# A change to a kernel

A Trainium2 kernel in raw Bass. Each change is traced through the code before it is run; then its result is given, and at the end why.

## The inputs

From the reference program:

~~~python
D_MODEL = 1024
BATCH = 1
SEQ = 512
DEPTH = 1
CHUNK = 64
N_MEM = 256
EPS = 1e-6
NEG_INF = -1e30
N_NORMS = 6
BRANCH_DIM = D_MODEL // 2
N_BRANCH = 3
HEAD_DIM = 64
A_Q_HEADS = BRANCH_DIM // HEAD_DIM
A_KV_HEADS = 2
A_GROUP = A_Q_HEADS // A_KV_HEADS
A_Q_DIM = A_Q_HEADS * HEAD_DIM
A_KV_DIM = A_KV_HEADS * HEAD_DIM
WINDOW = 128
WINDOW_CHUNKS = WINDOW // CHUNK
ATT_BLOCK = 128
SGU_CHUNK = 128
SGU_GROUPS = 4
SGU_DIM = BRANCH_DIM
SGU_GROUP_DIM = SGU_DIM // SGU_GROUPS
POOL_WINDOWS = (2, 4, 8, 16)
POOL_GROUPS = 4
POOL_DIM = BRANCH_DIM
POOL_GROUP_DIM = POOL_DIM // POOL_GROUPS
IN_SIZES = (A_Q_DIM, A_KV_DIM, A_KV_DIM, SGU_DIM, SGU_DIM, POOL_DIM, N_BRANCH * D_MODEL)
IN_DIM = A_Q_DIM + 2 * A_KV_DIM + 2 * SGU_DIM + POOL_DIM + N_BRANCH * D_MODEL
MEM_HEADS = 4
MEM_HEAD_DIM = 128
MEM_DIM = MEM_HEADS * MEM_HEAD_DIM
D_FF = 4 * D_MODEL
MLA_HEADS = 8
MLA_Q_RANK = 384
MLA_KV_RANK = 256
MLA_NOPE_DIM = 64
MLA_ROPE_DIM = 32
MLA_V_DIM = 64
FOX_HEADS = 8
def setup_inputs(seed=0):
    out = dict(first_inputs(seed))
    for name, value in second_inputs(seed + 1).items():
        if name != "x":
            out[name + "_2"] = value
    return out
def setup_inputs(seed=0):
    import zlib
    import numpy as np
    out = dict(_drawn_inputs(seed))
    spreads = {}
    factors = {'attn_sinks': 8.0,
     'b_ada_2': 8.0,
     'norm1_g_2': 8.0,
     'mla_qa_g_2': 8.0,
     'mla_kva_g_2': 8.0,
     'w_uq_2': 4.902,
     'mla_q_g_2': 8.0,
     'mla_k_g_2': 8.0,
     'fox_q_g_2': 8.0,
     'fox_k_g_2': 8.0,
     'b_f_2': 4.184,
     'norm2_g_2': 8.0}
    for name, (base, spread) in spreads.items():
        noise = np.random.default_rng([zlib.crc32(name.encode()), seed]).standard_normal(out[name].shape)
        drawn = base * np.exp(spread * noise) if base else spread * noise
        out[name] = __import__('jax').numpy.asarray(drawn.astype(out[name].dtype))
    for name, factor in factors.items():
        out[name] = (out[name] * factor).astype(out[name].dtype)
    return out
~~~

## The kernel

This version passes the check below. Parts that the changes do not touch are left out, as marked.

~~~python
import math
from contextlib import ExitStack
import numpy as np
import concourse.bass as bass
from concourse import mybir
F32 = mybir.dt.float32
U32 = mybir.dt.uint32
I32 = mybir.dt.int32
ALU = mybir.AluOpType
ACT = mybir.ActivationFunctionType
AX_X = mybir.AxisListType.X
P = 128
SEQ = 512
NT = SEQ // P
HALVES = 2
TH = NT // HALVES
W = TH * P
D = 1024
KB = D // P
N_MEM = 256
EPS = 1e-6
FAR = 1e30
FF_BLOCKS = 32
CH = 1024
RING = 5
ADA_RING = 8
TOPK = 16
HEADS = 8
N_KEYS = 128
QK = 96
FQK = 66
ROPE_HALF = 16
POOL_PAD = 16
CW = W + POOL_PAD
ROWS_PER_TILE = HEADS * TOPK
HALF_ROWS = TH * ROWS_PER_TILE
N_ROWS_ALL = NT * ROWS_PER_TILE
U_BUFS = 8
V_BUFS = 8
PH = 2
PAIR = PH * TOPK
# ... lines 42 to 48 stand in the diff
N_CG = P // CG
PER_HEAD = TOPK // N_CG
PER_PAIR = PH * PER_HEAD
WIDE = N_CG * P
U_MORE, V_MORE = 6, 8
U_WIDE, V_WIDE = HALF_ROWS + 2 * U_BUFS, HALF_ROWS
def slot_of(n, bufs, more, wide):
    m = n - wide
    if m < 0:
        return n % bufs, n // bufs
    k = m % (bufs + more)
    return k, m // (bufs + more) + (wide // bufs if k < bufs else 0)
def before_in_slot(n, bufs, more, wide):
    m = n - wide
    if m >= bufs + more:
# ... lines 64 to 72 stand in the diff
_at = 0
for _name, _n in (("c", 8), ("g0", 8), ("g1", 8), ("g2", 8), ("g3", 8), ("g4", 8), ("g5", 8),
                  ("g_mem", 8), ("pool_scale", 4), ("qa_g", 3), ("kva_g", 2), ("norm1_g", 8)):
    COLS[_name] = slice(_at, _at + _n)
    _at += _n
N_COLS = _at
ROWS = {}
_at = 0
for _name, _n in (("sinks", 8), ("b_f", 8), ("mla_q_g", QK), ("mla_k_g", QK), ("fox_q_g", 64), ("fox_k_g", 64)):
    ROWS[_name] = slice(_at, _at + _n)
    _at += _n
N_ROWS = _at
CST = {"ident": slice(0, 128), "mask_band": slice(128, 384), "mask_causal": slice(384, 896),
       "inv_freq": slice(896, 912), "iota": slice(912, 944), "tri": slice(944, 1072), "nibble": slice(1072, 1104),
       "place": slice(1104, 1112), "group": slice(1112, 1128)}
N_CST = 1128
STREAM = (("sgu_v", 4), ("pool_c", 4), ("sgu_u", 4), ("v_attn", 1), ("q_attn", 4), ("k_attn", 1),
          ("gate0", 8), ("branch0", 4), ("gate1", 8), ("branch1", 4), ("gate2", 8), ("branch2", 4),
          ("out", 8), ("kv_mem_k", 4), ("kv_mem_v", 4), ("q_mem", 4), ("o_mem", 4), ("up", 32), ("down", 32),
          ("cq_ckv", 5), ("misc", 1), ("fox_v", 4), ("uq", 3), ("ukv", 2), ("fox_q", 4), ("fox_k", 4), ("o2", 8), ("pq", 16))
N_CHUNKS = sum(n for _, n in STREAM)
FIRST_CHUNK = {}
_at = 0
for _name, _n in STREAM:
    FIRST_CHUNK[_name] = _at
    _at += _n
O2 = FIRST_CHUNK["o2"]
O2_EARLY_MM, O2_EARLY_STEPS = 12, 17
ORDER = [list(range(O2)) + [O2 + c for c in (0, 1, 4, 5, 2, 3, 6, 7, 4, 5)] + list(range(FIRST_CHUNK["pq"], N_CHUNKS)),
         [c for c in range(N_CHUNKS) if not FIRST_CHUNK["kv_mem_k"] <= c < FIRST_CHUNK["q_mem"]]]
OUTS = (("ss0", 1), ("sgu_v", 2), ("ss_mem", 1), ("pool_c", 4), ("sgu_u", 4), ("v_attn", 2), ("q_attn", 4), ("k_attn", 1), ("sp", 4), ("pooled", 4),
        ("gate0", 8), ("branch0", 8), ("gate1", 8), ("branch1", 8), ("gate2", 8), ("branch2", 8), ("out", 8), ("ss1", 1),
        ("kv_mem_k", 4), ("kv_mem_v", 2), ("q_first", 2), ("ss2", 1), ("q_mem", 2), ("o_mem", 8), ("ss3", 1), ("mod2", 2), ("mod3", 2), ("mod4", 2),
        ("up_first", 2), ("ss4", 1), ("up", 30), ("down", 8), ("ss5", 1), ("ss6", 1),
        ("cq", 5), ("misc", 2), ("ss_latent", 2), ("fox_v", 2), ("uq", 4), ("ukv", 4), ("fox_q", 2), ("fox_k", 2), ("fcum", 1),
        ("kT", 4), ("qT", 4), ("fkT", 4), ("fqT", 4), ("x_tok", 4), ("o2", 4), ("ss_next", 1), ("h2T", 4), ("pq", 32))
ONCE = ("ss0", "ss_mem", "kv_mem_k", "kv_mem_v", "mod2", "mod3", "mod4", "ss_next")
FIRST_OUTS = 2
ON_VECTOR = 3
GATES_EARLY = 6
GATES_STEPS = 18
MOD_EARLY = GATES_EARLY
MOD_MM, MOD_STEPS = 2 + 2 * KB, 8
FOX_K_EARLY = MOD_EARLY + 3
FOX_K_MM = 16
FOX_K_STEPS = 12
EARLY_OUTS = {"gate0": GATES_EARLY, "fox_k": 2}
LIN = [{}, {}]
_at = 0
for _h in range(HALVES):
    for _name, _n in OUTS:
        if _h and _name in ONCE:
            continue
        LIN[_h][_name] = _at
        _at += _n if _h else _n - EARLY_OUTS.get(_name, 0)
    LIN[_h]["end"] = _at
# ... lines 129 to 144 left out
STAGES = ("norm0", "sgu", "qkv", "band", "sp", "branch0", "branch1", "branch2", "out", "norm1", "q_mem", "mem", "o_mem",
          "norm2", "up", "down", "norm3", "cq", "lat", "fox_qk", "turn", "mla", "fturn", "fox", "o2", "h2", "pq", "end")
# ... lines 147 to 150 left out
class Steps:
    def __init__(self, eng, own):
        self.eng, self.own, self.count = eng, own, {}
    def __call__(self, ins, sem=None):
        sem = self.own if sem is None else sem
# ... lines 156 to 159 left out
class Pace:
# ... lines 161 to 163 left out
    def at(self, hf, stage, part=0.0):
        a = self.mark[hf, stage]
        b = self.mark[hf, STAGES[STAGES.index(stage) + 1]] if stage != "end" else a
        return a + part * (b - a)
    def dot(self, n):
        if n >= HALF_ROWS:
# ... lines 170 to 172 left out
    def batch(self, b):
        i = N_CG * b + N_CG - 1
        if i >= HALF_ROWS - V_HELD:
            return math.inf
        last = HALF_ROWS - 1 - V_LAG
        return self.dot(V_LAG + min(i, last)) + max(i - last, 0) * self.TAIL + self.BEHIND
class Between:
    def __init__(self, work):
        self.work, self.next = work, next(work)
    def until(self, now):
        while self.next is not None and self.next <= now:
            self.next = next(self.work, None)
    def rest(self):
        while self.next is not None:
            self.next = next(self.work, None)
def attention_plan():
# ... lines 189 to 191 left out
    for hf in range(HALVES):
        for kind, heads in (("band", 8), ("mem", 4), ("mla", 8), ("fox", 8)):
            units = []
            for tl in range(TH):
                t = TH * hf + tl
                for h in range(heads):
                    if kind == "band":
                        blocks = [tl, tl + 1] if t else [1]
                    elif kind == "mem":
# ... lines 201 to 218 left out
            plan[hf, kind] = dict(units=units, heads=heads, dv=512 // heads, end=u, ends=ends)
    return plan
def build(nc, T, out):
    plan = attention_plan()
    pace = Pace()
    with ExitStack() as ctx:
# ... lines 225 to 230 left out
        V0 = U0 + U_BUFS * D
        main = sb("main", [P, V0 + V_BUFS * D])
# ... lines 233 to 291 left out
        u_rows = region(U0, U_BUFS, D)
        v_rows = region(V0, V_BUFS, D)
        ring = sb("ring", [P, RING, CH])
        u_buf = [u_rows[:, i, :] for i in range(U_BUFS)] + [ring[:, i, :] for i in range(RING)] + [region(Z0, D)]
        v_buf = [v_rows[:, i, :] for i in range(V_BUFS)] + [region(F0 + 2048 + i * D, D) for i in range(7)] + [region(Z0 + D, D)]
# ... lines 297 to 326 left out
        mx, neg_m, row_sum, sink_e = [sm(2 * HEADS).rearrange("p (a b) -> p a b", a=2) for _ in range(4)]
# ... lines 328 to 334 left out
        ang, turns, sin_t, cos_t = [sm(NT * ROPE_HALF) for _ in range(4)]
# ... lines 336 to 342 left out
        idx_v = sb("idx_v", [P, 4, PAIR], U32)
        gate_w = sb("gate_w", [P, 2, PAIR])
        dots = sb("dots", [P, 2, PAIR])
        w_tok = sb("w_tok", [P, PAIR])
        best_v = sb("best_v", [P, PAIR])
# ... lines 348 to 369 left out
        names = ("consts_in cols_in rows_in x_in mem_in sgu_in sgu_back cnt_in ada_b_in pos_in sub_in rows_back gn2_in mem_back mla_back fox_back "
                 "vfox_back x2_back mem_saved kv_saved mla_saved rows_saved x2_saved "
                 "w_used x0_ready lin_ready lin_evacuated sq_ready sq_added rstd_ready rbc_ready h_ready mem_ready "
# ... lines 373 to 377 left out
                 "u_used gl_ready w_ready idx_turned idxT_ready w_turned wide_ready v_used y_freed y_ready stored "
                 "act_own dve_own").split()
        S = {n: sem(n) for n in names}
        w_landed = [sem(f"w_landed{i}") for i in range(RING)]
        ada_landed = [sem(f"ada_landed{i}") for i in range(ADA_RING)]
        u_landed = [sem(f"u_landed{i}") for i in range(U_BUFS + U_MORE)]
        v_landed = [sem(f"v_landed{i}") for i in range(V_BUFS + V_MORE)]
        block = ctx.enter_context(nc.Block())
        @block.sync
        def _(sp):
            w = T["w_stream"]
# ... lines 389 to 397 left out
            sp.dma_start(cols[:, :], T["cols"]).then_inc(S["cols_in"], 16)
            for hf in range(HALVES):
# ... lines 400 to 402 left out
                else:
                    weights(1, 4)
                    sp.wait_ge(S["lin_evacuated"], LIN[0]["end"])
                    sp.dma_start(region(Z0, 1024), T["sgu_rows"].to_broadcast([P, 1024])).then_inc(S["sgu_back"], 16)
                    sp.dma_start(w_pool, T["w_pool"]).then_inc(S["sgu_back"], 16)
                    sp.dma_start(w_spT, T["w_spT"]).then_inc(S["sgu_back"], 16)
                    weights(1, ORDER[1].index(FIRST_CHUNK["out"]) + RING + 1)
                    sp.wait_ge(S["lin_evacuated"], LIN[1]["out"])
# ... lines 411 to 414 left out
                    sp.wait_ge(S["lin_evacuated"], LIN[1]["down"] + KB)
# ... lines 416 to 424 left out
                    sp.wait_ge(S["av_done"], plan[1, "mla"]["end"])
                    sp.dma_start(v_mla[:, 0:TH, :], v_fox_d).then_inc(S["vfox_back"], 16)
                sp.wait_ge(S["av_done"], plan[hf, "fox"]["end"])
# ... lines 428 to 433 left out
                sp.dma_start(sub_keys, T["sub_keys"]).then_inc(S["sub_in"], 16)
                if hf == 0:
                    sp.wait_ge(S["lin_evacuated"], LIN[0]["o2"])
                    sp.dma_start(xT, T["xT"][1]).then_inc(S["x_in"], 16)
                weights(hf, pq + RING)
                if hf == 0:
                    sp.wait_ge(S["x2_ready"], 2 * TH)
                    sp.dma_start(x2_d, x_tok).then_inc(S["x2_saved"], 16)
                weights(hf, len(ORDER[hf]))
            sp.wait_ge(S["routed"], TH * HEADS)
            sp.wait_ge(S["x2_saved"], 16)
            sp.dma_start(x_back, x2_d).then_inc(S["x2_back"], 16)
            for t in range(NT):
                sp.wait_ge(S["y_ready"], t + 1)
                sp.dma_start(out[t * P:(t + 1) * P, :], x_back[:, t, :] if t < TH else x_tok[:, t - TH, :]).then_inc(S["stored"], 16)
            sp.wait_ge(S["stored"], 16 * NT)
        @block.gpsimd
        def _(gp):
            gp.memset(ones[:, :], 1.0).then_inc(S["ones_ready"], 1)
            gp.memset(eps[:, :], EPS).then_inc(S["ones_ready"], 1)
            gp.memset(w_wide[:, :], 0.0).then_inc(S["wide_zero"], 1)
            gp.memset(region(U0, 6 * D), 0.0).then_inc(S["acc_zero"], 1)
            gp.dma_start(memT, T["memT"]).then_inc(S["mem_in"], 16)
            gp.dma_start(region(Z0, 1024), T["sgu_rows"].to_broadcast([P, 1024])).then_inc(S["sgu_in"], 16)
            gp.dma_start(w_pool, T["w_pool"]).then_inc(S["sgu_in"], 16)
            gp.dma_start(w_spT, T["w_spT"]).then_inc(S["sgu_in"], 16)
            gp.dma_start(inv_cnt[:, :, :].rearrange("p a b -> p (a b)"), T["inv_cnt"].to_broadcast([P, 4 * POOL_PAD])).then_inc(S["cnt_in"], 16)
            gp.dma_start(rows[:, :], T["rows"].to_broadcast([P, N_ROWS])).then_inc(S["rows_in"], 16)
            gp.dma_start(pos_i[:, :], T["positions"]).then_inc(S["pos_in"], 16)
            gp.wait_ge(S["acc_zero"], 1)
            gp.dma_start(mod[0:1, :, :].rearrange("p a b -> p (a b)"), T["b_ada"]).then_inc(S["ada_b_in"], 16)
            for p in range(48):
                if p >= ADA_RING:
                    gp.wait_ge(S["ada_used"], p - ADA_RING + 1)
                k, s = p // 6, p % 6
                gp.dma_start(ada_ring[:, p % ADA_RING, :], T["w_ada"][k * P:(k + 1) * P, s * D:(s + 1) * D]).then_inc(ada_landed[p % ADA_RING], 16)
            gp.wait_ge(S["lin_evacuated"], LIN[0]["cq"])
            gp.dma_start(mod[:, 0, :], T["norm2_g"].to_broadcast([P, D])).then_inc(S["gn2_in"], 16)
            gp.wait_ge(S["gain2_ready"], 1)
            gp.dma_start(rows_d, mod[0:1, 2:5, :].rearrange("p a b -> p (a b)")).then_inc(S["rows_saved"], 16)
            def gather(rows_buf, table, slot, where, landed):
                gp.indirect_dma_start(rows_buf[slot], None, table,
                                      bass.IndirectOffsetOnAxis(ap=where, axis=0)).then_inc(landed[slot], 16)
            def gather_u(n):
                t, j = n // ROWS_PER_TILE, n % ROWS_PER_TILE
                if j % TOPK == 0:
                    gp.wait_ge(S["routed"], n // TOPK + 1)
# ... lines 481 to 487 stand in the diff
                    else:
                        gp.wait_ge(S["lin_evacuated"], LIN[1]["end"])
                gather(u_buf, T["peer_u"], u_slot(n)[0], idx[:, t % 2, j:j + 1], u_landed)
            def gather_v(n):
# ... lines 492 to 503 stand in the diff
                for m in range(HALF_ROWS):
                    gather_u(n0 + m)
                    for first, lag, count in ((n0 - V_HELD, HELD_FROM, V_HELD if hf else 0), (n0, V_LAG, HALF_ROWS)):
                        i = m - lag
                        if 0 <= i < count and i % N_CG == N_CG - 1:
                            for s in range(N_CG):
                                gather_v(first + i - (N_CG - 1) + s)
                for n in range(HALF_ROWS - V_LAG, HALF_ROWS - (0 if hf else V_HELD)):
                    gather_v(n0 + n)
        @block.tensor
        def _(pe):
            chunk = [0]
            release = [0]
            lin = [0]
            clock = [0.0]
            experts_now = [None]
            mm = pe.matmul
            EARLY, LATE, FIRST = 4.0, 5.0, 4.0
            def tick(us):
                clock[0] += us
                if experts_now[0] is not None:
                    experts_now[0].until(clock[0] - LATE)
            def fill():
                if experts_now[0] is not None:
                    experts_now[0].until(clock[0] + EARLY)
            def mmw(o, lhsT, rhs, **kw):
                ins = pe.matmul(o, lhsT, rhs, **kw)
                if release[0]:
                    ins.then_inc(S["w_used"], release[0])
                    release[0] = 0
                return ins
            def take():
                c = chunk[0]
                chunk[0] += 1
                pe.wait_ge(w_landed[c % RING], 16 * (c // RING + 1))
                return ring[:, c % RING, :]
            def bank():
                n = lin[0] - 3
                if n > 0:
                    pe.wait_ge(S["lin_evacuated"], n)
                lin[0] += 1
                return psum[(lin[0] - 1) % 4]
            def results(ins, n=1):
                ins.then_inc(S["lin_ready"], n)
                pace.lin += [clock[0]] * n
            def linear_fm(src, n_chunks, kb=KB, first_wait=None):
                for c in range(n_chunks):
                    w = take()
                    for m in range(KB // kb):
                        b = bank()
                        for k in range(kb):
                            if first_wait is not None and c == 0 and m == 0:
# ... lines 556 to 561 left out
            def tok_chunks(banks, src, c0, c1, n_chunks, width, kb=KB, first_wait=None):
                for c in range(c0, c1):
                    w = take()
                    for kk in range(kb // n_chunks):
                        k = c * (kb // n_chunks) + kk
                        if first_wait is not None:
# ... lines 568 to 574 left out
            def linear_tok(src, n_chunks, width, kb=KB, first_wait=None):
                banks = [bank() for _ in range(TH)]
# ... lines 577 to 579 left out
            def sums_of_added(hf, name, b=None):
                b = bank() if b is None else b
# ... lines 582 to 590 left out
            def sums(nb, first=0, sq=sqT, b=None, each=1):
                b = bank() if b is None else b
# ... lines 593 to 613 left out
            def mod_row(s):
                for half in range(2):
                    b = bank()
                    results(mm(b[:, :], ones[:, :], mod[:, s, half * 512:(half + 1) * 512], start=True, stop=True))
# ... lines 618 to 633 left out
            def mod_early():
                done = 0
                pe.wait_ge(S["ada_used"], 48)
                for half in range(2):
                    mm(early_bank[half][:, :], ones[:, :], mod[:, 5, half * 512:(half + 1) * 512], start=True, stop=True)\
# ... lines 639 to 665 left out
            def o2_early():
                done = 0
                pe.wait_ge(S["early_evacuated"], FOX_K_EARLY + TH)
                for half, tiles in ((0, range(TH)), (1, range(1))):
                    for c in range(2):
                        w = take()
                        for kk in range(2):
                            for t in tiles:
                                k = 2 * c + kk
                                mmw(o2_bank[half][t], oT[:, k, t * P:(t + 1) * P], w[:, kk * 512:(kk + 1) * 512],
# ... lines 676 to 680 left out
            def attend(hf, kind, each, q_of, k_of, v_of, early=None, total=0, steps=1):
# ... lines 682 to 684 left out
                pe.wait_ge(S["lin_evacuated"], lin[0])
# ... lines 686 to 688 left out
                for i in range(n + 6):
# ... lines 690 to 693 left out
                            pe.wait_ge(S["p_ready"], u - 1)
                        b0, nk = x["blocks"][0], len(x["blocks"]) * P
                        mm(s_bank[u % 2][:, 0:nk], q_of(x), k_of(x, b0 * P, nk), start=True, stop=True).then_inc(S["s_ready"], 1)
                        if i == 1:
                            fill()
                    if 2 <= i <= n + 1:
                        x = units[i - 2]
                        u = x["u"]
                        pe.wait_ge(S["p_ready"], u + 1)
                        turned_room(x["r"])
                        for j in range(len(x["blocks"])):
                            last = pe.transpose(pt_bank[x["r"] % 2][:, j * P:(j + 1) * P], probs[:, u % 3, j * P:(j + 1) * P], ident)
                        last.then_inc(S["pt_ready"], 1)
                    if 3 <= i <= n + 2:
                        x = units[i - 3]
                        u, g = x["u"], x["g"]
                        pe.wait_ge(S["pt_copied"], x["r"] + 1)
                        if x["h"] == 0 and g >= 1:
                            pe.wait_ge(S["o_normed"], g)
                        for j, kb_ in enumerate(x["blocks"]):
                            last = mm(o_bank[:, x["h"] * dv:(x["h"] + 1) * dv], probsT[:, u % 2, j * P:(j + 1) * P],
                                      v_of(x, kb_), start=j == 0, stop=j == len(x["blocks"]) - 1)
                        last.then_inc(S["av_done"], 1)
                    if i in ends:
                        x = ends[i]
                        pe.wait_ge(S["o_normed"], x["g"] + 1)
                        turned_room(x["ro"])
                        for j in range(4):
                            last = pe.transpose(pt_bank[x["ro"] % 2][:, j * P:(j + 1) * P], o_tok[:, j * P:(j + 1) * P], ident)
                        last.then_inc(S["pt_ready"], 1)
                    while early is not None and early_done < by_step(total, steps, i):
                        early_done = next(early)
                    tick(each)
                pe.wait_ge(S["pt_copied"], ends[max(ends)]["ro"] + 1)
            def turn_idx(k):
                pe.wait_ge(S["e_ready"], k + 1)
                if k >= 1:
                    pe.wait_ge(S["wide_ready"], PH * k)
                for h in range(PH):
                    last = mm(turn_bank[:, h * TOPK:(h + 1) * TOPK], placed_e[:, h * P:(h + 1) * P], cst[:, CST["group"]],
                              start=True, stop=True)
                last.then_inc(S["idx_turned"], 1)
            def turn_w(k):
                pe.wait_ge(S["w_ready"], k + 1)
                pe.wait_ge(S["idxT_ready"], k + 1)
                for h in range(PH):
                    last = pe.transpose(turn_bank[:, (h + 1) * P:(h + 2) * P], placed_w[:, h * P:(h + 1) * P], ident)
# ... lines 741 to 748 stand in the diff
                    pe.wait_ge(S["wide_ready"], h + 1)
                if q == 0 and t >= 1:
                    pe.wait_ge(S["y_freed"], t)
# ... lines 752 to 760 stand in the diff
                for k in range(NT * PAIRS):
                    b = PER_PAIR * k
                    if k == 0:
                        yield pace.dot(8)
                        turn_idx(0)
                        yield pace.batch(0) - 8.0
                        turn_w(0)
                    for q in range(PER_PAIR):
                        ends_half = (k + 1) % (TH * PAIRS) == 0
                        if q == (4 if ends_half else 1) and k + 1 < NT * PAIRS:
                            yield math.inf if ends_half else pace.batch(b + q) + EARLY - 1.0
                            turn_idx(k + 1)
                        if q == PER_PAIR - 1 and k + 1 < NT * PAIRS:
                            yield pace.batch(b + q)
                            turn_w(k + 1)
                        yield pace.batch(b + q) + (FIRST if (b + q) % CG == 0 else 0.0)
                        combine(b + q)
            def dense(hf):
                def mark(stage):
                    pace.mark[hf, stage] = clock[0]
                mark("norm0")
                mark("sgu")
                if hf == 0:
                    def x0_block(k):
                        pe.wait_ge(S["x0_ready"], k + 1)
                    b_sums, banks = bank(), [bank() for _ in range(TH)]
                    tok_chunks(banks, x0T, 0, 2, 4, 512, first_wait=x0_block)
                    pe.wait_ge(S["ones_ready"], 2)
                    sums_of_added(0, "x0", b_sums)
                    results(tok_chunks(banks, x0T, 2, 4, 4, 512, first_wait=x0_block), TH)
                    pe.wait_ge(S["consts_in"], 16)
                    spread()
                    sums_of_added(0, "mem")
                    linear_fm(hT, 4, first_wait=h_block)
                else:
                    linear_tok(hT, 4, 512, first_wait=h_block)
                    linear_fm(hT, 4)
                if hf == 0:
                    spread()
                linear_fm(hT, 4)
                mark("qkv")
                linear_tok(hT, 1, P)
                linear_fm(hT, 5)
                h_seen[0] += KB
                mark("band")
                pe.wait_ge(S["q_zero"], hf + 1)
                if hf:
                    pe.wait_ge(S["prev_ready"], 1)
# ... lines 809 to 826 left out
                for n, y in enumerate((yaT, uT, ycT)):
# ... lines 828 to 831 left out
                    if n == 2:
                        pe.wait_ge(S["lin_evacuated"], LIN[hf]["pooled"] + 4)
# ... lines 834 to 903 left out
                banks = [bank() for _ in range(TH)]
# ... lines 905 to 910 left out
                def linear_latent(first, nb, width):
                    ws = []
                    for half in range(2):
                        banks = [bank() for _ in range(TH)]
                        for k in range(nb):
                            if half == 0:
                                ws.append(take())
                            for t in range(TH):
                                last = mmw(banks[t][:, 0:width], cqT[:, first + k, t * P:(t + 1) * P],
                                           ws[k][:, half * width:(half + 1) * width], start=k == 0, stop=k == nb - 1)
# ... lines 921 to 974 left out
                for t in range(TH):
                    for half in range(2):
                        b = bank()
                        for j in range(4):
                            last = pe.transpose(b[:, j * P:(j + 1) * P], xT[:, half * 4 + j, t * P:(t + 1) * P], ident)
# ... lines 980 to 996 left out
                banks = [bank() for _ in range(TH)]
                if hf == 0:
                    banks[0] = o2_bank[1][0]
                def o2_last(t, k, w, first, end):
                    return mmw(banks[t][:, :], oT[:, k, t * P:(t + 1) * P], w[:, k % 2 * 512:(k % 2 + 1) * 512],
                               start=k == first, stop=k == end)
# ... lines 1003 to 1034 left out
                for t in range(TH):
                    pe.wait_ge(S["h2_ready"], TH * hf + t + 1)
                    for half in range(2):
                        b = bank()
                        for j in range(4):
                            last = pe.transpose(b[:, j * P:(j + 1) * P], h2_of(TH * hf + t)[:, (half * 4 + j) * P:(half * 4 + j + 1) * P], ident)
# ... lines 1041 to 1047 left out
                pe.wait_ge(S["lin_evacuated"], LIN[hf]["pq"])
                pe.wait_ge(S["sub_in"], 16 * (hf + 1))
                def key_scores(h):
                    pe.wait_ge(S["lin_evacuated"], LIN[hf]["pq"] + ((2, 6)[h] if h < 2 else 4 * h))
# ... lines 1052 to 1065 left out
                assert lin[0] == LIN[hf]["end"], (lin[0], LIN[hf]["end"])
                mark("end")
# ... lines 1068 to 1071 left out
        def _(ac):
# ... lines 1073 to 1079 left out
            def evac(dst, func=ACT.Copy, width=512, rows_=P, src=None, **kw):
                b = ready()
                s = b[0:rows_, 0:width] if src is None else src(b)
                ac.activation(dst, s, func, **kw).then_inc(S["lin_evacuated"], 1)
# ... lines 1084 to 1086 left out
            def squares(src_of, nb, wait=None, sq=sqT):
                for k in range(nb):
                    if wait is not None:
# ... lines 1090 to 1092 left out
            def norm_std(width, std=std, times=None):
# ... lines 1094 to 1097 left out
                if times is None:
                    ac.activation(std, b[:, 0:TH], ACT.Sqrt, scale=1.0 / width, bias=eps[:, 0:1]).then_inc(S["lin_evacuated"], 1)
                else:
                    for t in range(TH):
                        last = ac.activation(std[:, t:t + 1], b[:, t:t + 1], ACT.Sqrt, scale=times[:, t:t + 1], bias=eps[:, 0:1])
                    last.then_inc(S["lin_evacuated"], 1)
# ... lines 1104 to 1109 left out
            def mod_early():
                for half in range(2):
                    while by_step(MOD_MM, MOD_STEPS, (yield)) < half + 1:
                        pass
                    ac.wait_ge(S["early_ready"], MOD_EARLY + half + 1)
                    ac.activation(gate2[:, half * 512:(half + 1) * 512], early_bank[half][:, :], ACT.Copy).then_inc(S["early_evacuated"], 1)
# ... lines 1116 to 1136 left out
            def attend(hf, kind, dst, early=None):
                units, ends = plan[hf, kind]["units"], plan[hf, kind]["ends"]
                n = len(units)
                if early is not None:
                    next(early)
                for i in range(n + 6):
# ... lines 1143 to 1170 left out
                    if early is not None and i:
# ... lines 1172 to 1175 left out
                assert early is None, kind
# ... lines 1177 to 1180 left out
            def gelu(k):
                ac.wait_ge(S["u_used"], PAIR * (k + 1))
                ac.activation(dots[:, k % 2, :], dots[:, k % 2, :], ACT.Gelu_apprx_tanh).then_inc(S["gl_ready"], 1)
            def widen(h):
# ... lines 1185 to 1188 left out
                if h >= PH:
                    ac.wait_ge(S["v_used"], PER_HEAD * (h - PH + 1))
                lo, at_ = h % PH * WIDE, (1 + h % PH) * P
                step = P + GT
                ac.activation(w_wide[:, lo:lo + PER_HEAD * step].rearrange("p (i w) -> p i w", i=PER_HEAD)[:, :, 0:P]
                              .rearrange("p i (s c) -> p i s c", s=N_CG)[:, :, :, 0:GT],
                              turn_bank[:, at_:at_ + P].rearrange("p (s i a) -> p i s a", s=N_CG, i=PER_HEAD),
                              ACT.Copy).then_inc(S["wide_ready"], 1)
            def experts():
                for k in range(NT * PAIRS):
                    b = PER_PAIR * k
                    yield pace.dot(PAIR * k + 20)
                    gate_exp(k)
                    yield pace.dot(PAIR * k + PAIR - 1) + 12.0
# ... lines 1203 to 1211 left out
            def dense(hf):
                if hf == 0:
                    ac.dma_start(xT, T["xT"][0]).then_inc(S["x_in"], 16)
                    ac.dma_start(cst[:, :], T["cst"]).then_inc(S["consts_in"], 16)
# ... lines 1216 to 1243 left out
                for j in range(4):
                    b = ready()
                    ac.activation(q1T[0:64, j, :], b[0:64, 0:W], ACT.Copy, scale=-0.125)
                    ac.activation(q1T[64:128, 4 + j, :], b[64:128, 0:W], ACT.Copy, scale=-0.125).then_inc(S["lin_evacuated"], 1)
# ... lines 1248 to 1268 left out
                def z_evac(k, gain):
                    b = ready()
                    ac.activation(sqT[:, k, :], b[:, 0:W], ACT.Square).then_inc(S["sq_ready"], 1)
                    ac.activation(zT[:, k, :], b[:, 0:W], ACT.Copy, scale=cols[:, COLS[gain]][:, k:k + 1]).then_inc(S["lin_evacuated"], 1)
                def residual_pair(n, j, gain=None):
                    ac.wait_ge(S["x_ready"], KB // 2 * (3 * hf + n) + j + 1)
                    if gain is not None:
# ... lines 1276 to 1278 left out
                def mod_row(s):
                    for half in range(2):
                        evac(mod[:, s, half * 512:(half + 1) * 512])
# ... lines 1282 to 1292 left out
                if hf == 0:
                    for j in range(2):
                        evac(vm[:, j, :])
                    ac.wait_ge(S["lin_evacuated"], lin[0])
# ... lines 1297 to 1317 left out
                def square_hid(k):
                    ac.wait_ge(S["lin_evacuated"], out_at(LIN[hf], "up_first", "up", k) + 1)
# ... lines 1320 to 1342 left out
                for k in range(5):
# ... lines 1344 to 1346 left out
                    ac.activation(cqT[:, k, :], b[:, 0:W], ACT.Copy).then_inc(S["lin_evacuated"], 1)
# ... lines 1348 to 1362 left out
                def tok_squares(n, src, width):
                    if n >= 1:
                        ac.wait_ge(S["tok_ss"], 4 * hf + n)
                    ac.wait_ge(S["lin_evacuated"], lin[0])
# ... lines 1367 to 1372 left out
                for half in range(2):
                    for t in range(TH):
                        evac(q_tok[:, t, :, :].rearrange("p h d -> p (h d)")[:, half * 384:(half + 1) * 384], width=384)
# ... lines 1376 to 1406 left out
                if hf == 0:
                    ac.wait_ge(S["lin_evacuated"], lin[0])
# ... lines 1409 to 1417 left out
                if hf == 0:
                    ac.wait_ge(S["lin_evacuated"], lin[0])
# ... lines 1420 to 1423 left out
                for t in range(TH):
                    for half in range(2):
                        evac(x_tok[:, t, half * 512:(half + 1) * 512])
# ... lines 1427 to 1442 left out
                for t in range(TH):
                    for half in range(2):
                        evac(h2T[:, half * 4:half * 4 + 4, t * P:(t + 1) * P], src=lambda b: b[:, :].rearrange("p (a b) -> p a b", a=4))
# ... lines 1446 to 1457 left out
                assert lin[0] == LIN[hf]["end"]
            for hf in range(HALVES):
                dense(hf)
            ac.wait_ge(S["lin_evacuated"], LIN[1]["end"])
            for t in range(TH):
                for half in range(2):
                    ac.activation(psum[2 * t + half][:, :], h2_b[:, t, half * 512:(half + 1) * 512], ACT.Copy).then_inc(S["h2_copied"], 1)
            experts_now.rest()
        @block.vector
        def _(ve):
            st = Steps(ve, S["dve_own"])
            norms = [0]
            def evacuated(n):
                experts_now.until(pace.lin[n - 1])
                ve.wait_ge(S["lin_evacuated"], n)
            spreads = [0]
            def factor(sums_out, std=std, rstd=rstd, times=None):
                norms[0] += 1
                ve.wait_ge(S["lin_evacuated"], sums_out + 1)
                st(ve.reciprocal(rstd, std), None if times is not None else S["rstd_ready"])
                if times is not None:
# ... lines 1479 to 1488 left out
            def add_squares(hf, name, of):
                for k in range(KB - 1):
                    experts_now.until(pace.lin[LIN[hf][of] + k])
# ... lines 1492 to 1522 left out
            def attend(hf, kind, early=None):
# ... lines 1524 to 1527 left out
                for i in range(n + 5):
                    until(hf, kind, i / (n + 6))
                    if i < n:
# ... lines 1531 to 1541 left out
                        elif kind == "mem":
# ... lines 1543 to 1549 left out
                    if i in ends:
# ... lines 1551 to 1557 left out
                        if x["ro_prev"] is not None:
# ... lines 1559 to 1562 left out
                    if early is not None:
                        next(early, None)
                assert early is None or next(early, None) is None
# ... lines 1566 to 1571 left out
            def route(n):
# ... lines 1573 to 1576 left out
                ve.wait_ge(S["lin_evacuated"], LIN[hf]["pq"] + ks_out(h, t % TH) + 1)
# ... lines 1578 to 1608 left out
            def gather_lists(k):
                if k >= 1:
                    ve.wait_ge(S["idx_turned"], k)
                t, c = k // PAIRS, k % PAIRS * PAIR
                st(ve.tensor_tensor(spread_out(placed_e[:, :]), place_each(idx[:, t % 2, c:c + PAIR]), place_b, ALU.mult), S["e_ready"])
# ... lines 1614 to 1616 left out
            def turned_idx(k):
                ve.wait_ge(S["idx_turned"], k + 1)
                if k >= 4:
                    ve.wait_ge(S["v_used"], PER_PAIR * (k - 3))
                st(ve.tensor_copy(idx_v[:, k % 4, :], turn_bank[:, 0:PAIR]), S["idxT_ready"])
            def dot(n):
                t, j = n // ROWS_PER_TILE, n % PAIR
                slot, fills = u_slot(n)
                ve.wait_ge(u_landed[slot], 16 * (fills + 1))
                h2 = h2_of(t)
                if n >= HALF_ROWS + FROM_PSUM:
                    ve.wait_ge(S["h2_copied"], 2 * TH)
                    h2 = psum_all[:, (t - TH) * D:(t - TH + 1) * D]
                st(ve.tensor_tensor_reduce(out=u_buf[slot], in0=h2, in1=u_buf[slot], scale=1.0,
                                           scalar=0.0, op0=ALU.mult, op1=ALU.add, accum_out=dots[:, n // PAIR % 2, j:j + 1]), S["u_used"])
            def weigh(k):
                ve.wait_ge(S["gate_exp"], k + 1)
                g3 = gate_w[:, k % 2, :].rearrange("p (h s) -> p h s", h=PH)
                st(ve.reduce_sum(gsum, g3, axis=AX_X))
                st(ve.reciprocal(gsum, gsum))
                st(ve.tensor_tensor(g3, g3, gsum.unsqueeze(2).to_broadcast([P, PH, TOPK]), ALU.mult))
                ve.wait_ge(S["gl_ready"], k + 1)
                st(ve.tensor_tensor(w_tok[:, :], dots[:, k % 2, :], gate_w[:, k % 2, :], ALU.mult))
                if k >= 1:
                    ve.wait_ge(S["w_turned"], k)
                st(ve.tensor_tensor(spread_out(placed_w[:, :]), place_each(w_tok[:, :]), place_b, ALU.mult), S["w_ready"])
            def finish(t):
                ve.wait_ge(S["v_used"], CG * (t + 1))
                for half in range(2):
                    hs = slice(half * 512, (half + 1) * 512)
                    st(ve.tensor_tensor(h2_of(t)[:, hs], y_bank[half][:, :], gate2[:, hs], ALU.mult),
                       S["y_freed"] if half else None)
            def add_back(t):
                if t < TH:
                    ve.wait_ge(S["x2_back"], 16)
                x = x_back[:, t, :] if t < TH else x_tok[:, t - TH, :]
                st(ve.tensor_tensor(x, x, h2_of(t), ALU.add), S["y_ready"])
            def experts():
                for hf in range(HALVES):
                    n0, r0, k0 = hf * HALF_ROWS, hf * TH * HEADS, hf * TH * PAIRS
                    yield pace.dot(n0) - 12.0
                    for r in (r0, r0 + 1):
                        for _ in route(r):
                            yield pace.dot(n0)
                    gather_lists(k0)
                    routing = None
                    for n in range(n0, n0 + HALF_ROWS):
                        k, j = n // PAIR, n % PAIR
                        yield pace.dot(n)
                        dot(n)
                        if j == 4 and k > k0:
                            weigh(k - 1)
                        if j % TOPK == 6 and n // TOPK + 2 < r0 + TH * HEADS:
                            routing = route(n // TOPK + 2)
                        if j % TOPK >= 6 and routing is not None:
                            yield pace.dot(n) + 1.3
                            next(routing, None)
                        if j == 24:
                            turned_idx(k)
                        if j == PAIR - 2 and k + 1 < k0 + TH * PAIRS:
                            for _ in routing:
                                pass
                            gather_lists(k + 1)
                        if hf and n == n0 + HELD_FROM + V_HELD + 10:
                            finish(1)
                            add_back(0)
                            add_back(1)
                        if n == n0 + ROWS_PER_TILE + V_LAG + 4:
                            finish(TH * hf)
                            if hf:
                                add_back(TH)
                    yield pace.dot(n0 + HALF_ROWS - 1) + 6.0
                    weigh(k0 + TH * PAIRS - 1)
                finish(3)
                add_back(3)
            experts_now = Between(experts())
            BEHIND = dict.fromkeys(("band", "mem", "lat", "fox_qk", "turn", "mla", "fturn", "fox"), 10.0)
            def until(hf, stage, part=0.0):
                if hf:
                    experts_now.until(pace.at(hf, stage, part) - BEHIND.get(stage, 0.0))
            def dense(hf):
                lin = LIN[hf]
                def zero_q():
                    st(ve.memset(q1T[64:128, 0:4, :], 0.0))
                    st(ve.memset(q1T[0:64, 4:8, :], 0.0), S["q_zero"])
                if hf == 0:
                    ve.wait_ge(S["cols_in"], 16)
                    ve.wait_ge(S["x_in"], 16)
                    for k in range(KB):
                        st(ve.tensor_scalar(x0T[:, k, :], xT[:, k, :], cols[:, COLS["g0"]][:, k:k + 1], None, ALU.mult), S["x0_ready"])
                    add_pairs(0, "x0")
                    factor(lin["ss0"])
                    add_pairs(0, "mem")
                    spread_done()
                    scale_blocks(hT, xT, cols[:, COLS["g0"]], KB, S["h_ready"])
                    ve.wait_ge(S["sig_c"], 1)
                    st(ve.tensor_tensor(silu_c, silu_c, cols[:, COLS["c"]], ALU.mult), S["silu_ready"])
                    st(ve.memset(cT[:, :, 0:POOL_PAD], 0.0))
                else:
                    ve.wait_ge(S["lin_evacuated"], LIN[0]["end"])
                    ve.wait_ge(S["x2_saved"], 16)
                    st(ve.tensor_copy(cT[:, :, 0:POOL_PAD], c_prev[:, :, :]))
                    st(ve.tensor_copy(k1T[:, 0:P], k_prev[:, :]))
                    st(ve.tensor_copy(v1[:, 0, :], v_prev[:, :]), S["prev_ready"])
                if hf:
                    zero_q()
                until(hf, "sgu")
                ve.wait_ge(S["sgu_back" if hf else "sgu_in"], 48)
                st(ve.memset(w_spT[64:P, :, 0:64], 0.0), S["wsp_ready"])
                until(hf, "sgu", 0.4)
                if hf == 0:
                    spread(lin["ss_mem"])
                    scale_blocks(memT, memT, cols[:, COLS["g_mem"]], KB, S["mem_ready"])
                for t in range(TH):
                    evacuated(lin["sgu_v"] + t + 1)
# ... lines 1732 to 1870 left out
                def fox_k_early():
                    v = fk_ext.rearrange("p t h d -> p (t h) d")[:, :, 0:64]
                    for _ in range(FOX_K_STEPS + 3):
# ... lines 1874 to 1929 left out
                for half in range(2):
                    hs = slice(half * 512, (half + 1) * 512)
                    until(hf, "o2", 0.55 + 0.4 * half)
                    for t in range(TH):
                        evacuated(lin["o2"] + half * TH + t + 1)
                        st(ve.tensor_tensor(o2_tok[:, t, hs], o2_tok[:, t, hs], row_of(hf, 0)[:, hs], ALU.mult))
                        st(ve.tensor_tensor(x_tok[:, t, hs], x_tok[:, t, hs], o2_tok[:, t, hs], ALU.add), S["x2_ready"])
                        if half and t and hf:
                            shift_h2(0)
                        if half:
# ... lines 1940 to 1942 left out
                if hf == 0:
# ... lines 1944 to 1946 left out
                    experts_now.until(pace.at(0, "end"))
# ... lines 1948 to 1968 left out
def lay_out(i):
    g = lambda n: np.asarray(i[n])
    x, w_in, w_in2 = g("x")[0], g("w_in")[0], g("w_in_2")
    col = lambda v: v.reshape(-1, P).T
    fm = lambda a: a.T.reshape(-1, P, a.shape[0]).transpose(1, 0, 2)
# ... lines 1974 to 1992 left out
    want = [n for _, n in STREAM[:-2]] + [4, 4, 16]
    assert counts == want, (counts, want)
    gn = g("g_norm")[0]
    cols = np.concatenate([col(g("c_2")[0])] + [col(gn[k]) for k in range(6)] +
                          [col(g("g_mem")[0]), col(g("pool_scale")[0]), col(g("mla_qa_g_2")), col(g("mla_kva_g_2")),
                           col(g("norm1_g_2"))], axis=1)
# ... lines 1999 to 2013 left out
    return {
# ... lines 2015 to 2019 left out
        "positions": c_(g("positions_2")[0].reshape(NT, P).T), "b_ada": c_(g("b_ada_2")[None]), "w_ada": c_(g("w_ada_2")),
        "norm2_g": c_(g("norm2_g_2")[None]),
        "sub_keys": c_(g("sub_keys_2").reshape(2 * HEADS, N_KEYS, P).transpose(2, 0, 1)),
        "peer_u": c_(g("peer_u_2")), "peer_v": c_(g("peer_v_2")),
    }
def kernel(**inputs):
# ... lines 2026 to 2029 left out
    T = {n: nc.dram_tensor("in_" + n, a.shape, mybir.dt.from_np(a.dtype), kind="ExternalInput").ap() for n, a in arrays.items()}
    out = nc.dram_tensor("out", (SEQ, D), F32, kind="ExternalOutput").ap()
    build(nc, T, out)
    r = run_bass_kernel_spmd(nc, [{"in_" + n: a for n, a in arrays.items()}], core_ids=[0])
    return np.asarray(r.results[0]["out"]).reshape(1, SEQ, D)
~~~

## The check

Each version is built for the chip and then run in the instruction-level simulator with its race detector on. The run must end, and the outputs must be finite and agree with the reference within bounds. A version can fail by a data race, a semaphore race, a deadlock, NaN or inf, wrong values, a read of memory that it has not written, or a refusal by the build. The simulator fills memory that was never written with NaN and refuses most reads of bytes that still belong to an earlier tile.

## Change 1, to the kernel above

~~~diff
--- before.py
+++ after.py
@@ -42,7 +42,8 @@
 PAIRS = HEADS // PH
 GT = P // TOPK
 V_LAG = PAIR + 8
-V_HELD = 24
+V_HELD = 16
+V_IN_U = 216
 HELD_FROM = 8
 FROM_PSUM = 32
 CG = 32
@@ -64,9 +65,12 @@
         return n - bufs - more
     return n - bufs if m < bufs else None
 def u_slot(n):
-    return slot_of(n, U_BUFS, U_MORE, U_WIDE)
+    slot, fills = slot_of(n, U_BUFS, U_MORE, U_WIDE)
+    return slot, fills + (1 if n >= HALF_ROWS and slot < U_BUFS else 0)
 def v_slot(n):
     return slot_of(n, V_BUFS, V_MORE, V_WIDE)
+def in_u(n):
+    return V_IN_U <= n < V_IN_U + U_BUFS
 def group_of(n):
     return PER_HEAD * (n % N_CG) + n % TOPK // N_CG
 COLS = {}
@@ -481,7 +485,9 @@
                 if n == 0:
                     gp.wait_ge(S["h2_ready"], TH)
                     gp.wait_ge(S["rows_saved"], 16)
-                if n >= U_BUFS:
+                if HALF_ROWS <= n < HALF_ROWS + U_BUFS:
+                    gp.wait_ge(S["v_used"], (V_IN_U + n - HALF_ROWS) // N_CG + 1)
+                elif n >= U_BUFS:
                     before = before_in_slot(n, U_BUFS, U_MORE, U_WIDE)
                     if before is not None:
                         gp.wait_ge(S["u_used"], before + 1)
@@ -492,12 +498,18 @@
                 k, col = n // PAIR, n % PAIR // TOPK * TOPK + group_of(n)
                 if n % PAIR == 0:
                     gp.wait_ge(S["idxT_ready"], k + 1)
+                if in_u(n):
+                    gp.wait_ge(S["u_used"], HALF_ROWS - U_BUFS + n - V_IN_U + 1)
+                    gather(u_buf, T["peer_v"], n - V_IN_U, idx_v[:, k % 4, col:col + 1], u_landed)
+                    return
                 if n >= V_BUFS:
                     before = before_in_slot(n, V_BUFS, V_MORE, V_WIDE)
-                    if before is not None:
+                    if before is None:
+                        gp.wait_ge(S["lin_evacuated"], LIN[1]["end"])
+                    elif in_u(before):
+                        gp.wait_ge(S["v_used"], (before - V_BUFS) // N_CG + 1)
+                    else:
                         gp.wait_ge(S["v_used"], before // N_CG + 1)
-                    else:
-                        gp.wait_ge(S["lin_evacuated"], LIN[1]["end"])
                 gather(v_buf, T["peer_v"], v_slot(n)[0], idx_v[:, k % 4, col:col + 1], v_landed)
             for hf in range(HALVES):
                 n0 = hf * HALF_ROWS
@@ -741,8 +753,12 @@
                 last.then_inc(S["w_turned"], 1)
             def combine(b):
                 for s in range(N_CG):
-                    slot, fills = v_slot(N_CG * b + s)
-                    pe.wait_ge(v_landed[slot], 16 * (fills + 1))
+                    n = N_CG * b + s
+                    if in_u(n):
+                        pe.wait_ge(u_landed[n - V_IN_U], 16 * (HALF_ROWS // U_BUFS + 1))
+                    else:
+                        slot, fills = v_slot(n)
+                        pe.wait_ge(v_landed[slot], 16 * (fills + 1 - (1 if n >= V_IN_U + U_BUFS and slot < V_BUFS else 0)))
                 h, i = divmod(b, PER_HEAD)
                 t, q = divmod(b, CG)
                 if i == 0:
@@ -752,9 +768,10 @@
                 for half in range(2):
                     for s in range(N_CG):
                         lo = h % PH * WIDE + i * P + s * CG
-                        slot, _ = v_slot(N_CG * b + s)
+                        n = N_CG * b + s
+                        rows_of = u_buf[n - V_IN_U] if in_u(n) else v_buf[v_slot(n)[0]]
                         last = mm(y_bank[half][s * CG:(s + 1) * CG, :], w_wide[:, lo:lo + CG],
-                                  v_buf[slot][:, half * 512:(half + 1) * 512],
+                                  rows_of[:, half * 512:(half + 1) * 512],
                                   start=q == 0, stop=q == CG - 1, skip_group_check=True)
                 last.then_inc(S["v_used"], 1)
             def experts():
~~~

### Trace

1. The hunks, in order.
   - Constants: `V_HELD` goes from 24 to 16, and `V_IN_U = 216` is new.
   - `u_slot` adds one fill for `n >= HALF_ROWS` in slots 0..7. `in_u` selects v rows 216..223.
   - `gather_u`: rows 256..263 wait on `v_used` in place of `u_used`.
   - `gather_v`: rows 216..223 go to `u_buf[n - 216]` and increment `u_landed`. The successors of those rows in `v_buf` wait on an older batch.
   - `combine`: waits on `u_landed` or a corrected `v_landed` value, and reads either `u_buf` or `v_buf`.
   - Moved without being edited: every user of `V_HELD`, namely `pace.batch`, the held and tail gather loops, and `n == n0 + HELD_FROM + V_HELD + 10` on Vector.

2. Constants. PAIR = 2*16 = 32, PAIRS = 4, CG = 32, N_CG = 4, PER_HEAD = 4, PER_PAIR = 8, HALF_ROWS = 256, V_LAG = 40, U_WIDE = 272, V_WIDE = 256. Batch b covers v rows 4b..4b+3. Half 0 holds batches 0..63 and pairs 0..7.

3. Fill counts of u slots. Does the extra v row keep the counts right?
   - In half 0 each slot 0..7 gets 32 rows, so its semaphore reaches 512.
   - The v row raises it to 528, and `combine` waits for 16*(256//8 + 1) = 528.
   - Row 256 has fills 32+1, so `dot` waits for 16*34 = 544, which is right.
   - Row 272 has m = 0, so fills are 34+1 after 35 earlier fills of slot 0, which is right.
   - Slots 8..13 take no extra row and no correction.

4. Overwrites of u slots.
   - v row 216+i waits `u_used >= 249+i`, which is the dot of row 248+i, and 248+i lies in slot i. That dot was the last reader and writer of the slot.
   - Row 256+i waits `v_used >= (216+i)//4 + 1`. For i = 0 that is 55, so combine(54) is done; for i = 7 it is 56, so combine(55) is done.
   - Those batches hold exactly rows 216..223. The PE wait on 528 is therefore met before the next increment can start, so the semaphore stays ordered too.

5. Slots and fills of v rows.
   - Row 224's predecessor 216 now lies in u, so the wait is (216-8)//4 + 1 = 53, meaning combine(52), which read row 208 from the same slot 0.
   - Slot 0 has by then been filled by rows 0..208, 27 times. Row 224 is the 28th, and the expected value is 16*(28+1-1) = 448 = 16*28.
   - Row 256 follows 31 real fills and is expected at 16*32. Rows in slots 8..15 are uncorrected, rightly.

6. Which rows are gathered, and when. In half 0 the loop ends with rows 212..215 at m = 255, and the tail takes 216..239. In half 1 the held loop takes i = 0..15 at lag 8, so rows 240..255 come by m = 23. No row is lost or repeated. `idx_v` slot 2 (pair 6) is rewritten by pair 10 after `v_used` 56, so row 223's indices are still there.

7. Can the tail gathers lock? Row 223 waits `u_used` 256, which needs only u rows and earlier batches: turned_idx(7) waits `v_used` 32. combine(55) is preceded by turn_w(7), which waits `w_ready` 8; weigh(7) follows dot(255) on Vector and does not need half 1's gathers. gather_u(260), which waits 56, is therefore reached.

8. PE order at the end of pair 7. `pace.batch` now returns inf from i = 243, that is from batch 60; batches 58 and 59 move into the paced part, and their head 14 was already widened for batch 56. In pair 7, `q == 4` emits turn_idx(8) before combine(60). It needs `e_ready` 9 from gather_lists(8), which precedes dot(256). That is available.

9. The last batch of pair 7, q = 7, k = 7. The lines are `if q == PER_PAIR - 1 and k + 1 < NT * PAIRS:` with `turn_w(k + 1)`, and only then `combine(b + q)`. So PE executes turn_w(8) before combine(63). turn_w(8) begins with `pe.wait_ge(S["w_ready"], k + 1)`, that is `w_ready >= 9`. The Trainium skill states that TensorE matmuls start and complete in program order, and these waits sit in the same engine stream, so combine(63) cannot pass.

10. Who supplies the ninth `w_ready`? Each `weigh` increments it once. Half 0 runs weigh(0..6) inside its loop and weigh(7) after it, giving 8. The ninth is weigh(8), from `if j == 4 and k > k0: weigh(k - 1)` with k = 9, j = 4, which is n = 9*32 + 4 = 292.

11. Where does Vector stand before row 292? The moved test is `if hf and n == n0 + HELD_FROM + V_HELD + 10`. Its value is now 256 + 8 + 16 + 10 = 290; with 24 it was 298. At n = 290 Vector runs finish(1), whose first line is `ve.wait_ge(S["v_used"], CG * (t + 1))`, that is 64. `v_used` gains one per combine, so 64 needs combine(63).

12. Is there another way round? Vector waits at row 290 for combine(63). PE waits in turn_w(8) for weigh(8). weigh(8) is behind row 290 in Vector's own stream, and per the Trainium skill VectorE is strict FIFO. No other line increments `w_ready` or `v_used`. With the old value, row 298 came six rows after weigh(8) and the wait could be met. The pacing changes where lines fall among dense work, not their order inside each `experts` generator, so the cycle stands on every schedule.

13. Remaining places, briefly. The operands of `combine` keep their shapes: `u_buf` slots 0..7 and `v_buf` slots are both [P, D] rows in SBUF. finish(0) (row 172) and finish(2) (row 428) do not depend on `V_HELD`.

14. Weighing. The slot sharing itself closes on all counts. The shortened `V_HELD` carries finish(1) from row 298 to row 290, ahead of weigh(8) at row 292, while PE wants weigh(8)'s result before the batch that finish(1) awaits. The run is expected to stop with Vector on `v_used` at 63 of 64 and PE on `w_ready` at 8 of 9. No earlier fault was found on the printed lines.

Verdict before the run: it deadlocks (chance of passing: 3 in 100).

### Result

The version deadlocked.

~~~text
DeadlockException: Deadlock detected!
simulate(): machine quiescent with 7 timeline(s) still parked — deadlock:
  Core 0: DVE waits for PE, PE waits for DVE.
  Core 0: DVE is stuck at I-18280 (TensorTensor, kernel.py:1664): v_used (Sem194) is 63 and must be >= 64. PE I-11361 (Matmult, kernel.py:773) would add 1, but comes 12 instructions after I-11347, where PE is stuck; 64 more instructions would add to it.
  Core 0: PE is stuck at I-11347 (EventSemaphore, just before kernel.py:752): w_ready (Sem189) is 8 and must be >= 9. DVE I-18309 (TensorTensor, kernel.py:1659) would add 1, but comes 19 instructions after I-18280, where DVE is stuck; 7 more instructions would add to it.
  Core 0: ACT is stuck at I-14346 (EventSemaphore, just before kernel.py:1210): w_turned (Sem192) is 8 and must be >= 9. PE I-11349 (Matmult, kernel.py:752) would add 1, but comes 2 instructions after I-11347, where PE is stuck; 7 more instructions would add to it.
  Core 0: PL is stuck at I-3226 (RegisterMove, just before kernel.py:479): v_used (Sem194) is 63 and must be >= 64. PE I-11361 (Matmult, kernel.py:773) would add 1, but comes 12 instructions after I-11347, where PE is stuck; 64 more instructions would add to it.
  Core 0: SP is stuck at I-839 (DMACopy, kernel.py:452): y_ready (Sem196) is 0 and must be >= 1. DVE I-18285 (TensorTensor, kernel.py:1670) would add 1, but comes 3 instructions after I-18280, where DVE is stuck; 3 more instructions would add to it.
~~~

## Trying a fix

Steps 9 to 12 already found this fault: DVE's `v_used` 63 of 64 is `finish(1)` at row 290, PE's `w_ready` 8 of 9 is `turn_w(8)`. The repair can put `finish(1)` after `weigh(8)`; offset 18 restores row 298 and keeps `V_HELD = 16`.

~~~diff
--- before.py
+++ after.py
@@ -1695,5 +1695,5 @@
                                 pass
                             gather_lists(k + 1)
-                        if hf and n == n0 + HELD_FROM + V_HELD + 10:
+                        if hf and n == n0 + HELD_FROM + V_HELD + 18:
                             finish(1)
                             add_back(0)
~~~

At row 298 `weigh(8)` has run, so `turn_w(8)` and combine(63) can finish. Pool first needs `v_used` 63 at row 299 and 64 at row 303, both after it has issued the gather for row 298, so no new cycle appears. The slot and fill counts of the moved rows were recounted and close. The remaining risk is a race or miscount in half 1 that the deadlock hid; it looks small. Chance of passing: 88 in 100.

The patched version passed the check.

The pass confirms that the order removes the cycle; the patched version was not run on a chip. The patch cures the fault and keeps `V_HELD = 16` and the shared u slots. It gives up only the earlier row for `finish(1)`. The test still depends on `V_HELD`: a value below 10 would put `finish(1)` before row 292 again.

## Why change 1 failed

A wait on one in-order engine must stand after every increment that its producer needs from that same engine. The rule comes from the code's waits and the skill pages: VectorE's queue is strict FIFO, and TensorE's matmuls start and complete in program order. Before the change, a margin of six rows protected these lines. Both waits would be unsatisfiable on a chip too, so it would hang (not run).

The trace in hindsight. The forecast was right, by the real cause. Steps 9 to 12 decided it, and they hold.

The pass of the patched version, which keeps the shared u slots, settles the doubts of steps 3 to 8 for the simulator: the fill counts, the overwrite waits and the tail gathers. Step 8's remark on which batches `pace.batch` leaves unpaced follows from its printed test, while the times of the paced ones rest partly on left-out lines of `Pace`; the finding needs neither. Step 13's view that finish(0) and finish(2) are independent of `V_HELD` follows from the printed condition with `V_LAG`.

To carry over. When a constant that sizes a schedule is changed, recompute every other place that uses it as an instruction position, and check on each in-order engine that a moved wait still comes after the increments its producer needs from that engine.
